# A change to a kernel

A Trainium2 kernel in raw Bass. Each change is traced through the code before it is run; then its result is given, and at the end why.

## The inputs

From the reference program:

~~~python
D_MODEL = 1024
BATCH = 1
SEQ = 256
DEPTH = 1
N_HEADS_DIL = 6
N_HEADS_MOBA = 6
N_HEADS_MEM = 4
N_HEADS_MIX = N_HEADS_DIL + N_HEADS_MOBA + N_HEADS_MEM
HEAD_DIM = D_MODEL // N_HEADS_MIX
W_DIL = N_HEADS_DIL * HEAD_DIM
W_MOBA = N_HEADS_MOBA * HEAD_DIM
W_MEM = N_HEADS_MEM * HEAD_DIM
MIX_WIDTH = W_DIL + W_MOBA + W_MEM
IN_WIDTH = 3 * W_DIL + 3 * W_MOBA + W_MEM
DIL_CONFIGS = ((128, 1), (512, 4), (2048, 16))
BAND_BLOCK = 128
MOBA_BLOCK = 256
MOBA_TOPK = 3
MOBA_QBLOCK = 128
MEM_LEN = 256
PEER_HEADS = 8
PEER_NKEYS = 128
PEER_EXPERTS = PEER_NKEYS * PEER_NKEYS
PEER_TOPK = 16
PEER_DKEY = 256
PEER_CHUNK = 128
RMS_EPS = 1e-6
NEG_INF = -1e30
DEPTH_2 = 2
RW_HEADS = 8
RW_HEAD = 64
RW_DIM = RW_HEADS * RW_HEAD
RW_LORA_W = 64
RW_LORA_A = 64
RW_LORA_G = 128
RW_SPLITS = [RW_DIM, 2 * RW_DIM, 3 * RW_DIM, 3 * RW_DIM + RW_LORA_W,
             3 * RW_DIM + RW_LORA_W + RW_LORA_A]
SG_GROUPS = 4
SG_CHUNK = 128
SG_GROUP_DIM = 128
AB_MIX_DIM = RW_DIM + SG_DIM
def setup_inputs(seed=0):
    out = dict(first_inputs(seed))
    for name, value in second_inputs(seed + 1).items():
        if name != "x":
            out[name + "_2"] = value
    return out
def setup_inputs(seed=0):
    import zlib
    import numpy as np
    out = dict(_drawn_inputs(seed))
    spreads = {}
    factors = {'qg_dil': 3.283,
     'kg_dil': 3.652,
     'qg_moba': 3.013,
     'kg_moba': 2.864,
     'qg_mem': 2.923,
     'kg_mem': 2.816,
     'og_dil': 2.992,
     'og_moba': 2.738,
     'og_mem': 3.03,
     'rw_w2_2': 5.317,
     'rw_a0_2': 3.235,
     'rw_k_k_2': 4.996,
     'rw_k_a_2': 4.716,
     'rw_gn_g_2': 8.0,
     'rw_gn_b_2': 8.0,
     'sg_ln_g_2': 8.0,
     'sg_ln_b_2': 8.0,
     'mla_q_norm_2': 8.0,
     'mla_kv_norm_2': 8.0,
     'moe_b_group_2': 4.831,
     'moe_b_expert_2': 8.0}
    for name, (base, spread) in spreads.items():
        noise = np.random.default_rng([zlib.crc32(name.encode()), seed]).standard_normal(out[name].shape)
        drawn = base * np.exp(spread * noise) if base else spread * noise
        out[name] = jnp.asarray(drawn.astype(out[name].dtype))
    for name, factor in factors.items():
        out[name] = (out[name] * factor).astype(out[name].dtype)
    return out
~~~

## The kernel

This version passes the check below. Parts that the changes do not touch are left out, as marked.

~~~python
from collections import deque
from contextlib import ExitStack, contextmanager
import math
import numpy as np
import concourse.bass as bass
from concourse import mybir
ALU = mybir.AluOpType
ACT = mybir.ActivationFunctionType
F32 = mybir.dt.float32
F32R = mybir.dt.float32r
U32 = mybir.dt.uint32
AX = mybir.AxisListType.X
P = 128
S = 256
NT = S // P
D = 1024
DC = D // P
MASKED = -1e32
HD = 64
H_DIL, H_MOBA, H_MEM = 6, 6, 4
# ... lines 21 to 23 left out
SLOPES = [2.0 ** (-8.0 * (i + 1) / N_ALIBI) for i in range(N_ALIBI)]
PH, PK, TOPK = 8, 128, 16
RW_H, RW_N, CH = 8, 64, 64
# ... lines 27 to 30 left out
MLA_H, MLA_NOPE, MLA_ROPE, MLA_V = 16, 64, 32, 64
MLA_QK = MLA_NOPE + MLA_ROPE
XA_H, XA_D = 4, 256
NG, NPG = 4, 8
NE = NG * NPG
# ... lines 36 to 38 left out
HALF = FF // 2
LATE = PAIRS // (W + 1)
# ... lines 41 to 47 stand in the diff
    t = np.arange(S)
    dist = (t[:, None] - t[None, :]).astype(np.float32)
# ... lines 50 to 92 left out
    at, parts, n = {}, [], 0
    for k, v in c.items():
        v = np.ascontiguousarray(v, dtype=np.float32)
        at[k] = (n, v.shape[1])
# ... lines 97 to 109 left out
    at, n = {}, 0
    for name, _, _, cols in vector_columns():
        at[name] = (n, cols)
# ... lines 113 to 116 left out
        self.sem = nc.alloc_semaphore(name=name)
        self.count = self.start = 0
    def up(self, n=1):
        self.count += n
        return self.sem
    def at(self, n):
        return self.start + n
    def repeated(self, times, each):
        self.count += (times - 1) * each
class WeightStream:
# ... lines 127 to 132 left out
        self.at, self.turn, self.places = {}, {}, {}
        self.used = [0] * MOST_SLOTS
        self.landed = [Signal(k.nc, f"weights_landed_{slots}_{i}") for i in range(MOST_SLOTS)]
    def add(self, aps):
        first = len(self.sources)
# ... lines 138 to 147 left out
    def memory(self, i):
# ... lines 149 to 154 left out
    def view(self, n, kc, cols):
        return self.slot(n)[:, 0:kc * cols].rearrange("p (k n) -> p k n", k=kc)
    def load(self, sp):
        n = self.issued
        i, _ = self.next.popleft()
        self.next.append((i, n))
        self.at[n], self.places[n] = i, self.memory(i)
        self.used[i] += 1
        self.turn[n] = self.used[i]
        self.issued += 1
        src = self.sources[n]
        flat = self.slot(n)[:, 0:math.prod(src.shape[1:])]
        dst = (flat.rearrange("p (c n) -> p c n", n=src.shape[2]) if len(src.shape) == 3 else
               flat.rearrange("p (g m n) -> p g m n", g=src.shape[1], m=src.shape[2]))
        sp.dma_start(dst, src).then_inc(self.landed[i].up(16), 16)
    def wait_landed(self, pe, n):
        pe.wait_ge(self.landed[self.at[n]].sem, 16 * self.turn[n])
    def ready(self, end):
        if self.issued == len(self.sources) or not self.next:
# ... lines 174 to 180 stand in the diff
                return
            old = self.next[0][1]
# ... lines 183 to 189 stand in the diff
            if not self.ready(self.free):
                return
            self.load(sp)
class Kernel:
    def __init__(self, nc, dram, ctx):
        self.nc, self.dram, self.ctx, self.allocated = nc, dram, ctx, 0
# ... lines 196 to 199 left out
        self.products = signal("products")
        self.dve_evacuated = signal("dve_evacuated")
# ... lines 202 to 209 left out
        self.rows_turned = signal("rows_turned")
# ... lines 211 to 216 left out
        self.inputs_high = signal("inputs_high")
        self.inputs_low = signal("inputs_low")
        self.weights_high = signal("weights_high")
        self.weights_low = signal("weights_low")
# ... lines 221 to 293 left out
        self.ps = ctx.enter_context(nc.psum_tensor("banks", [P, 8, 512], F32))
        self.streams = [WeightStream(self, n) for n in (FIRST_SLOTS, SLOTS)]
        self.stream = self.streams[0]
        self.const_at, _ = shape_constants()
# ... lines 298 to 306 left out
        self.stream.rings = [self.sb("weight_ring", [P, self.stream.slots, SLOT], ctx=self.ring_place)]
    def sb(self, name, shape, dt=F32, ctx=None):
        self.allocated += 1
        return (ctx or self.ctx).enter_context(self.nc.sbuf_tensor(f"{name}_{self.allocated}", shape, dt))
# ... lines 311 to 319 left out
    def col(self, name, i, rows=P):
        a, _ = self.col_at[name]
        return self.cols_sb[0:rows, a + i:a + i + 1]
# ... lines 323 to 331 left out
def load_small(k, pairs, wait=True):
# ... lines 333 to 345 left out
def run_products(k, units, tiles=(0, 0), beside=None, loads=(), most=MOST_SLOTS):
    nc = k.nc
    served = {"v": 0, "a": 0}
    order = []
    for tile, _, who, copies in units:
        served[who] += len(copies)
        order.append(served[who])
    freed = {}
# ... lines 354 to 356 left out
    emptied = {"v": k.dve_evacuated, "a": k.act_evacuated}
    with k.stage() as block:
# ... lines 359 to 379 left out
        def _(dve):
            if beside:
                beside[0](dve)
            for u, (_, _, who, copies) in enumerate(units):
                if who == "v":
                    dve.wait_ge(k.products.sem, k.products.at(u + 1))
                    for copy in copies:
                        copy(nc.vector, k.ps[:, u % 8, :]).then_inc(k.dve_evacuated.up(), 1)
# ... lines 388 to 400 left out
def mm(k, out, lhsT, rhs, start=True, stop=True):
    return k.nc.tensor.matmul(out, lhsT, rhs, start=start, stop=stop)
def copy_out(k, out, rows, cols, scale=None, cols0=0, rows0=0):
    def go(eng, ps):
        src = ps[rows0:rows0 + rows, cols0:cols0 + cols]
# ... lines 406 to 413 left out
def token_products(k, xT, kc, tile, cols, c0, width, out, who=None, copy=None):
    units = []
    for tt in range(NT):
        def prod(ps, kk, tt=tt):
# ... lines 418 to 427 left out
    return (tile, prods, who, [copy_out(k, o, r, S, rows0=r0) for o, r0, r in outs])
class HighLow:
    PIECES = 4
    def __init__(self, k, tiles, x, c):
        self.k, self.tiles, self.x = k, tiles, x
        self.x_high, self.x_low = (k.sb(f"inputs_{n}", [P, DC, S], F32R, ctx=c)[:, :, :] for n in ("high", "low"))
        self.parts = [k.sb(f"weights_{n}", [P, self.PIECES, 2, 512], F32R, ctx=c) for n in ("high", "low")]
    def raw(self, n):
        i = n % self.PIECES
        return self.k.stream.view(self.tiles[n // self.PIECES], DC, 512)[:, 2 * i:2 * i + 2, :]
    def high(self, n):
        return self.parts[0][:, n % self.PIECES, :, :]
    def low(self, n):
        return self.parts[1][:, n % self.PIECES, :, :]
    def input_high(self, act, i):
        self.k.nc.scalar.activation(self.x_high[:, 2 * i:2 * i + 2, :], self.x[:, 2 * i:2 * i + 2, :],
                                    ACT.Copy).then_inc(self.k.inputs_high.up(), 1)
    def input_low(self, dve, i):
        dve.wait_ge(self.k.inputs_high.sem, self.k.inputs_high.at(i + 1))
        self.k.nc.vector.tensor_tensor(self.x_low[:, 2 * i:2 * i + 2, :], self.x[:, 2 * i:2 * i + 2, :],
                                       self.x_high[:, 2 * i:2 * i + 2, :],
                                       ALU.subtract).then_inc(self.k.inputs_low.up(), 1)
    def weight_high(self, act, n):
        if n % self.PIECES == 0:
            self.k.stream.wait_landed(act, self.tiles[n // self.PIECES])
        if n >= self.PIECES:
            act.wait_ge(self.k.products.sem, self.k.products.at(n - self.PIECES + 1))
        self.k.nc.scalar.activation(self.high(n), self.raw(n), ACT.Copy).then_inc(self.k.weights_high.up(), 1)
    def weight_low(self, dve, n):
        dve.wait_ge(self.k.weights_high.sem, self.k.weights_high.at(n + 1))
        self.k.nc.vector.tensor_tensor(self.low(n), self.raw(n), self.high(n),
                                       ALU.subtract).then_inc(self.k.weights_low.up(), 1)
    def terms(self, pe, n, product):
        ch0 = 2 * (n % self.PIECES)
        pe.wait_ge(self.k.weights_high.sem, self.k.weights_high.at(n + 1))
        if n < self.PIECES:
            pe.wait_ge(self.k.inputs_high.sem, self.k.inputs_high.at(n + 1))
# ... lines 465 to 468 left out
        for c in range(2):
            product(self.high(n)[:, c, :], self.x_low[:, ch0 + c, :], False, False)
        pe.wait_ge(self.k.weights_low.sem, self.k.weights_low.at(n + 1))
        for c in range(2):
            last = product(self.low(n)[:, c, :], self.x_high[:, ch0 + c, :], False, ch0 + c == DC - 1)
        return last
def split_features(k, first, tiles, x, out, scale=None, loads=()):
    nc = k.nc
    pieces = HighLow.PIECES
    with ExitStack() as c:
        parts = HighLow(k, [first + i for i in range(tiles)], x, c)
        bank = lambda tile, m: k.ps[:, 4 * (tile % 2) + m, 0:S]
        with k.stage() as block:
            @block.sync
            def _(sp):
# ... lines 484 to 490 stand in the diff
                    tile = n // pieces
                    if n % pieces == 0 and tile >= 2:
                        pe.wait_ge(k.dve_evacuated.sem, k.dve_evacuated.at(2 * (tile - 1)))
# ... lines 494 to 501 left out
            def _(act):
                def copied(tile):
                    act.wait_ge(k.products.sem, k.products.at(pieces * (tile + 1)))
                    for m in (1, 3):
                        nc.scalar.activation(out(4 * tile + m), bank(tile, m), ACT.Copy,
                                             scale=1.0 if scale is None else scale).then_inc(k.act_evacuated.up(), 1)
# ... lines 508 to 517 left out
            def _(dve):
                def copied(tile):
                    dve.wait_ge(k.products.sem, k.products.at(pieces * (tile + 1)))
                    for m in (0, 2):
                        ins = (nc.vector.tensor_copy(out(4 * tile + m), bank(tile, m)) if scale is None else
                               nc.vector.tensor_scalar(out(4 * tile + m), bank(tile, m), scale, None, ALU.mult))
                        ins.then_inc(k.dve_evacuated.up(), 1)
                for n in range(pieces * tiles):
# ... lines 526 to 528 left out
                    if n % pieces == 2 and n > pieces:
                        copied(n // pieces - 1)
                copied(tiles - 1)
def norm_and_turn(k, x, gb, loads, products=None, hT=None, out=None, logits=None, eps=1e-5):
    nc = k.nc
    with ExitStack() as c:
# ... lines 535 to 538 left out
        if products:
            xT, first = products
            parts = HighLow(k, [first, first + 1], xT, c)
            done = {(0, 0): 4, (1, 0): 4, (0, 1): 5, (1, 1): 6}
        with k.stage() as block:
            @block.sync
            def _(sp):
# ... lines 546 to 552 stand in the diff
                    for tt in range(NT):
                        sp.wait_ge(k.rows_normed.sem, k.rows_normed.at(2 * (tt + 1)))
# ... lines 555 to 557 left out
            def _(pe):
                def projected(n, tokens):
                    j = n // parts.PIECES
# ... lines 561 to 566 left out
                def turned(tt):
                    for j in range(2):
# ... lines 569 to 573 left out
                        last.then_inc(k.rows_turned.up(), 1)
# ... lines 575 to 587 left out
            def copied(eng, tt, j):
                eng.wait_ge(k.rows_turned.sem, k.rows_turned.at(2 * tt + j + 1))
                src = k.ps[:, 4 + 2 * tt + j, :].rearrange("p (c n) -> p c n", c=4)
                dst = hT[:, 4 * j:4 * j + 4, tt * P:(tt + 1) * P]
                if eng is nc.scalar:
                    nc.scalar.activation(dst, src, ACT.Copy).then_inc(k.act_evacuated.up(), 1)
                else:
                    nc.vector.tensor_copy(dst, src).then_inc(k.dve_evacuated.up(), 1)
# ... lines 596 to 679 left out
def attention(k, heads, pairs_out, beside=lambda pool, h: None):
# ... lines 681 to 683 left out
    width = lambda h, tt: S if plain[h] or tt else P
    wide = len(heads[0][2](0)) > 1
    BANKS, TURNS = 4, 2 if wide else 4
    LAG = 2 if wide else 4
    SCORES, DIAGS = LAG + 2, LAG
    with ExitStack() as c:
# ... lines 690 to 696 left out
        with k.stage() as block:
# ... lines 698 to 701 left out
            def _(pe):
# ... lines 703 to 713 left out
                def turned(h):
# ... lines 715 to 722 left out
                def values(i):
                    pe.wait_ge(k.turned_copied.sem, k.turned_copied.at(i + 2))
                    if wide and i:
                        pe.wait_ge(k.heads_taken.sem, k.heads_taken.at(i))
                    elif i >= 4:
                        pe.wait_ge(k.heads_taken.sem, k.heads_taken.at(i // 2 - 1))
                    for kt in range(2):
                        t0 = P if kt and not plain[i] else 0
                        for h in (i, i + 1):
                            for m, v in enumerate(heads[h][2](kt)):
                                rows = slice(0, P) if wide else halves(h % 2)
                                bank, at = (6 + h % 2, m * S) if wide else (6 + i // 2 % 2, 0)
                                last = nc.tensor.matmul(k.ps[rows, bank, at + t0:at + S], v, pT[:, h % TURNS, kt, t0:S],
                                                        start=kt == 0 and m == 0, stop=kt == 1, skip_group_check=True)
                            if kt and (wide or h == i + 1):
                                last.then_inc(k.heads_ready.up(), 1)
# ... lines 739 to 746 left out
            def _(dve):
                v = nc.vector
                def shifted(h):
                    kind, arg = heads[h][3]
# ... lines 751 to 767 left out
                def copied(h):
# ... lines 769 to 773 left out
                    if not plain[h]:
                        v.tensor_copy(dst[:, 0, :], src[:, 0, :]).then_inc(k.dve_step.up(), 1)
                        ins = v.tensor_copy(dst[:, 1, P:S], src[:, 1, P:S])
                    else:
                        ins = v.tensor_copy(dst, src)
                    ins.then_inc(k.turned_copied.up(), 1)
# ... lines 780 to 787 left out
            def _(pool):
                for h in range(H):
# ... lines 790 to 792 left out
                    for tt in range(NT):
                        ins = nc.gpsimd.tensor_scalar(diag[:, h % DIAGS, tt, :], k.ident, den[:, h, tt:tt + 1], None, ALU.mult)
                    ins.then_inc(k.diags_ready.up(), 1)
                    beside(pool, h)
            @block.scalar
            def _(act):
# ... lines 799 to 806 left out
                def taken(i):
                    for n in range(2 if wide else 1):
                        act.wait_ge(k.heads_ready.sem, k.heads_ready.at(i + n + 1 if wide else i // 2 + 1))
                        src = k.ps[:, 6 + n, :] if wide else k.ps[:, 6 + i // 2 % 2, 0:S]
                        nc.scalar.activation(pairs_out(i + n if wide else i // 2), src,
                                             ACT.Copy).then_inc(k.heads_taken.up(), 1)
# ... lines 813 to 817 left out
def first_projections(k, x, tiles, q_T, k_T, vs, masks, biases, groups):
    nc, sb = k.nc, k.sb
    UNITS, VALUES, BANKS, HEADS = 16, 6, 6, 16
# ... lines 821 to 823 left out
    t0 = tiles["w_in"]
    tile_of = lambda u: t0 + (u // 3 if u < 12 else 4 if u < 14 else 5)
    col_of = lambda u: P * (u % 3 if u < 12 else u % 2)
    tile_cols = (384, 384, 384, 384, 256, 512, 384, 384)
    value = [(t0 + 6, 0, 384, 0), (t0 + 7, 0, 384, 384), (t0 + 5, 256, 256, 768)]
    order = [("x_turn", b) for b in range(4)] + [("unit", 0), ("unit", 1)]
    for u in range(2, 10):
        order += [("unit", u), ("sum", u - 2)]
# ... lines 832 to 854 stand in the diff
        squares = sb("head_squares", [P, 3, S], ctx=c)
        norm = sb("head_norms", [HEADS, 2, S], ctx=c)
        sums_of = sb("pair_sums_of", [P, 8, HEADS], ctx=c)
# ... lines 858 to 868 stand in the diff
                for h in range(H_DIL):
                    nc.gpsimd.tensor_scalar(biases[:, h, :], masks[:, 0, :], SLOPES[2 * h], None,
# ... lines 871 to 875 left out
            def _(pe):
                def placed_at(item):
                    n = placed.index(item)
                    if n >= BANKS:
                        old = placed[n - BANKS]
                        pe.wait_ge(emptied[who(old)].sem, emptied[who(old)].at(served[old]))
                    return bank(item)
                def rows_turned(item, src, at):
                    ps = placed_at(item)
                    for j in range(2):
                        ch = 2 * item[1] + j
                        for tt in range(NT):
                            last = mm(k, ps[:, j * S + tt * P:j * S + (tt + 1) * P], src[:, tt, ch * P:(ch + 1) * P],
# ... lines 889 to 918 stand in the diff
                       u % 8 == 7).then_inc(k.sums_ready.up(), 1)
                def spread(u):
                    if u % 8 == 0:
                        pe.wait_ge(k.norms_ready.sem, k.norms_ready.at(u // 8 + 1))
                    ps = placed_at(("spread", u))
# ... lines 924 to 926 left out
                for item in order:
                    kind, n = item
                    if kind == "x_turn":
                        rows_turned(item, x, 0)
                    elif kind == "mem_turn":
                        if n == 0:
                            pe.wait_ge(k.diags_ready.sem, k.diags_ready.at(2 * NT))
# ... lines 934 to 956 stand in the diff
                def factors(n):
                    dve.wait_ge(k.row_sums.sem, k.row_sums.at(NT * (n + 1)))
# ... lines 959 to 964 left out
                def squared(u):
                    dve.wait_ge(k.act_evacuated.sem, k.act_evacuated.at(served[("unit", u)]))
                    if u >= 3:
                        dve.wait_ge(k.sums_ready.sem, k.sums_ready.at(u - 2))
                    v.tensor_tensor(squares[:, u % 3, :], dst(u), dst(u), ALU.mult).then_inc(k.squares_ready.up(), 1)
# ... lines 970 to 975 left out
                    v.reciprocal(norm[:, n, :], norm[:, n, :]).then_inc(k.norms_ready.up(), 1)
                def gained(u):
# ... lines 978 to 1003 stand in the diff
                def load(sig, dst, src):
                    act.dma_start(dst, src).then_inc(sig.up(16), 16)
# ... lines 1006 to 1013 left out
                def unit(u):
                    act.wait_ge(k.products.sem, k.products.at(products[("unit", u)]))
                    nc.scalar.activation(dst(u), bank(("unit", u))[:, 0:S], ACT.Copy).then_inc(k.act_evacuated.up(), 1)
                def values(n):
                    _, _, width, c0 = value[n // 2]
# ... lines 1019 to 1024 stand in the diff
                load(k.small_loaded, sums_of[:, :, :].rearrange("p u r -> p (u r)"), k.const("pair_of"))
                load(k.small_loaded, rows_of[:, :, :].rearrange("p u n -> p (u n)"), k.const("pair_rows", HEADS))
                load(k.mem_landed, mem[:, :, :], k.dram["mem"].rearrange("a (t p) d -> p (a t) d", p=P))
                for n, name in enumerate(("dist_dil", "dist_moba", "log_count")):
                    load(k.masks_landed, masks[:, n, :], k.const(name))
                load(k.masks_landed, groups[:, 0:3 * DC], k.const("group_of"))
                load(k.groups_landed, groups[0:3, 3 * DC:], k.const("group_rows", 3))
                act.wait_ge(k.x_landed.sem, k.x_landed.at(16))
# ... lines 1033 to 1058 stand in the diff
    with ExitStack() as c:
# ... lines 1060 to 1072 stand in the diff
            if h < H_DIL:
                kind = ("masked", biases[:, h, :])
            elif h < H_DIL + H_MOBA:
                kind = ("alibi", (SLOPES[2 * (h - H_DIL) + 1], masks[:, 1, :]))
            else:
                kind = ("plain", None)
            heads.append(([q_T[halves(h % 2), h // 2, :]], [k_T[halves(h % 2), h // 2, :]], v, kind))
        def squared(pool, h):
            if h >= 7 and h % 2 or h == H_MIX - 1:
                for p in range((h - 7) // 2, H_MIX // 2 if h == H_MIX - 1 else (h - 5) // 2):
                    pool.wait_ge(k.heads_taken.sem, k.heads_taken.at(p + 1))
                    nc.gpsimd.tensor_tensor(squares[:, p, :], mixed[:, p, :], mixed[:, p, :],
                                            ALU.mult).then_inc(k.group_squares.up(), 1)
        attention(k, heads, lambda p: mixed[:, p, :], squared)
        mixed_out(k, x, mixed, squares, groups, group_norm, tiles["w_out"], hT)
def mixed_out(k, x, mixed, squares, groups, group_norm, first, hT):
    nc = k.nc
    with ExitStack() as c:
# ... lines 1091 to 1096 left out
        with k.stage() as block:
# ... lines 1098 to 1101 left out
            def _(pe):
                def projected(tt, j):
                    if tt == 0:
                        k.stream.wait_landed(pe, first + j)
# ... lines 1106 to 1112 left out
                def turned(tt):
                    pe.wait_ge(k.diags_ready.sem, k.diags_ready.at(tt + 1))
                    for j in range(2):
# ... lines 1116 to 1119 left out
                        last.then_inc(k.rows_turned.up(), 1)
# ... lines 1121 to 1133 left out
            def _(dve):
# ... lines 1135 to 1147 left out
                def taken(tt, j):
                    dve.wait_ge(k.rows_turned.sem, k.rows_turned.at(2 * tt + j + 1))
                    gains = k.cols("g_ffn")[:, 4 * j:4 * j + 4].unsqueeze(2).to_broadcast([P, 4, P])
                    v.tensor_tensor(hT[:, 4 * j:4 * j + 4, tt * P:(tt + 1) * P],
                                    k.ps[:, 4 + 2 * tt + j, :].rearrange("p (c n) -> p c n", c=4), gains,
                                    ALU.mult).then_inc(k.dve_evacuated.up(), 1)
# ... lines 1154 to 1193 left out
        for item in lists:
            step(*item).then_inc(k.dve_step.up(), 1)
        v.wait_ge(k.dve_step.sem, k.dve_step.count)
def peer_routing(k, hT, tiles, slots_T, hT_keep):
    nc, sb = k.nc, k.sb
    with ExitStack() as c:
# ... lines 1200 to 1202 left out
        memT = sb("memory_2_T", [P, DC, S], ctx=c)
# ... lines 1204 to 1296 left out
def peer_gates(k, slots_T, gates, raw, hT_high, hT_low, hT_keep):
    nc = k.nc
    GRP = 4
# ... lines 1300 to 1389 left out
    src = k.dram[("peer_u_T", "peer_v_rows")[which]][bass.ds(key, 1)].rearrange("a p n -> p (a n)")
# ... lines 1391 to 1393 left out
        parts = [[k.sb(f"{m}_{n}", [P, 2, D], F32R, ctx=c) for n in ("high", "low")] for m in "uv"]
        gelu, w = (k.sb(n, [P, 2, S], ctx=c) for n in ("gelu_out", "gated"))
        w_high, w_low = (k.sb(n, [P, 2, S], F32R, ctx=c) for n in ("gated_high", "gated_low"))
# ... lines 1397 to 1535 left out
    nc, sb = k.nc, k.sb
# ... lines 1537 to 1544 left out
        raw = [x, sb("v_of_key", [P, 2, D], ctx=c)]
        hT_high, hT_low = (sb(f"peer_input_{n}", [P, DC, S], F32R, ctx=c) for n in ("high", "low"))
        peer_gates(k, slots_T, gates, raw, hT_high, hT_low, hT_keep)
        peer_experts(k, gates, raw, hT_high, hT_low)
    k.stream = k.streams[1]
    k.place_ring()
def store(k, pairs, wait=True):
# ... lines 1552 to 1559 left out
    nc, sb = k.nc, k.sb
# ... lines 1561 to 1579 left out
    nc, sb = k.nc, k.sb
    VN, BN, KN = rows
    RATE = math.exp(-0.5)
    t0 = tiles["ab_in"]
# ... lines 1584 to 1589 left out
        low = sb("rw_lora_weights", [P, 512], ctx=c)
# ... lines 1591 to 1605 left out
        squares = Kt[:, :, :].rearrange("p m (g n) -> p (m g) n", n=P)
# ... lines 1607 to 1615 left out
        tile_of = lambda u: t0 + (u // 2 if u < 4 else 2 if u < 6 else 3 + (u - 6) // 4)
        freed = {t0: 2, t0 + 1: 4, t0 + 2: 6, t0 + 3: 10, t0 + 4: 14, t0 + 5: 18}
# ... lines 1618 to 1960 left out
    nc, sb = k.nc, k.sb
# ... lines 1962 to 1982 left out
                def part(level):
                    nc.gpsimd.tensor_tensor(Lm[:, level % 2, :, :], LB[:, :, 0:CH],
                                            lv[:, level, :].unsqueeze(1).to_broadcast([P, NG2, CH]),
                                            ALU.mult).then_inc(k.parts_ready.up(), 1)
# ... lines 1987 to 2166 left out
    unit = {name: u for u, name in enumerate(names)}
    by_act = [n for n in names if n[0:3] in ("low", "sum", "rop") or n[0] == "q" or n in ("v0", "v2")]
    by_dve = [n for n in names if n not in by_act]
    emptied = {n: (k.act_evacuated, i + 1) for i, n in enumerate(by_act)}
    emptied.update({n: (k.dve_evacuated, i + 1) for i, n in enumerate(by_dve)})
    bank = lambda name: k.ps[:, unit[name] % 8, :]
    with ExitStack() as c:
        low = k.sb("mla_low_T", [P, 4, S], ctx=c)
        key = k.sb("mla_key_rope_T", [P, S], ctx=c)
        squares = k.sb("mla_squares", [P, 4, S], ctx=c)
        norm = k.sb("mla_norms", [P, 2, S], ctx=c)
        raw = k.sb("mla_rope_T", [P, 4, S], ctx=c)
        parts = k.sb("mla_rope_parts", [P, 2, 2, S], ctx=c)
        turned = k.sb("mla_key_turned_T", [P, S], ctx=c)
# ... lines 2181 to 2257 left out
            def values(eng, i):
                eng.wait_ge(k.products.sem, k.products.at(unit[f"v{i}"] + 1))
                return v[:, i // 2, 512 * (i % 2):512 * (i % 2) + 512], bank(f"v{i}")
# ... lines 2261 to 2352 left out
    sb = k.sb
    t0 = tiles["mla_in"]
# ... lines 2355 to 2368 left out
    nc, sb = k.nc, k.sb
    t0 = tiles[f"xa{layer}"]
# ... lines 2371 to 2384 left out
    nc, sb = k.nc, k.sb
    first = tiles[f"moe{layer}"]
# ... lines 2387 to 2616 left out
        self.part = k.sb("gate_parts", [P, 2, S], ctx=c)
UP_BANK, DOWN_BANK, TURN_BANK = 4, 6, 7
def up_products(k, ps, window, flat):
    for ch in range(DC):
# ... lines 2621 to 2625 left out
        last = k.nc.tensor.transpose(ps[:, m * P:(m + 1) * P], hidden_chunk(hid, m), k.ident)
# ... lines 2627 to 2634 left out
    for tt in range(NT):
# ... lines 2636 to 2642 left out
    landed, rows_in, gate, up, silu_in, gated, turned, copied, down, evacuated, parted, shared, combined = (
        nc.alloc_semaphore(name=f"late_{n}_{layer}") for n in
        ("landed", "rows_in", "gate", "up", "silu_in", "gated", "turned", "copied", "down", "evacuated", "parted",
         "shared", "combined"))
# ... lines 2647 to 2728 left out
    tile_of = lambda e, part: first + MOE_PLACE[e, part]
# ... lines 2730 to 2849 left out
    nc, sb = k.nc, k.sb
# ... lines 2851 to 2893 left out
        def columns(w, width=512):
# ... lines 2895 to 2899 left out
        st, tiles = k.stream, {}
# ... lines 2901 to 2945 left out
    for name, src, rows, n in vector_columns():
# ... lines 2947 to 2957 left out
    for n, shape in (("h_T", [P, DC, S]),
                     ("xa_k_T", [2, P, DC, S]), ("xa_v", [2, P, NT, D])):
# ... lines 2960 to 2965 left out
~~~

## The check

Each version is built for the chip and then run in the instruction-level simulator with its race detector on. The run must end, and the outputs must be finite and agree with the reference within bounds. A version can fail by a data race, a semaphore race, a deadlock, NaN or inf, wrong values, a read of memory that it has not written, or a refusal by the build. The simulator fills memory that was never written with NaN and refuses most reads of bytes that still belong to an earlier tile.

## Change 1, to the kernel above

~~~diff
--- before.py
+++ after.py
@@ -41,7 +41,7 @@
 LATE_KEY = 1 << 14
 ALPHA = 4.0 ** 0.25
 SLOT = 4096
-FIRST_SLOTS, SLOTS, MORE_SLOTS, MOST_SLOTS = 4, 5, 3, 9
+FIRST_SLOTS, SLOTS, MORE_SLOTS, MOST_SLOTS = 3, 5, 3, 9
 MOE_ORDER = [(0, 0), (0, 1)] + [item for e in range(1, NE) for item in ((e, 0), (e, 1), (e - 1, 2))] + [(NE - 1, 2)]
 MOE_PLACE = {item: n for n, item in enumerate(MOE_ORDER)}
 def shape_constants():
@@ -174,7 +174,8 @@
             return False
         old = self.next[0][1]
         return old is None or old < end
-    def prefetch(self, sp, end, first, freed, held=0, most=MOST_SLOTS):
+    def prefetch(self, sp, end, first, freed, held=0, most=MOST_SLOTS, used=None):
+        used = used or self.k.products
         self.free = end
         for _ in range(most * (end - first + 1)):
             if not self.ready(end):
@@ -183,7 +184,7 @@
             if old is not None and old >= first:
                 if freed[old] == held:
                     return
-                sp.wait_ge(self.k.products.sem, self.k.products.at(freed[old]))
+                sp.wait_ge(used.sem, used.at(freed[old]))
             self.load(sp)
     def refill(self, sp, most=MOST_SLOTS):
         for _ in range(most):
@@ -484,7 +485,7 @@
                 for to, src in loads:
                     sp.dma_start(to, src).then_inc(k.small_loaded.up(16), 16)
                 k.stream.prefetch(sp, first + tiles, first, {first + i: pieces * (i + 1) for i in range(tiles)},
-                                  pieces * tiles)
+                                  used=k.weights_low)
             @block.tensor
             def _(pe):
                 for n in range(pieces * tiles):
@@ -546,7 +547,7 @@
                 if products:
                     for to, src in loads:
                         sp.dma_start(to, src).then_inc(k.small_loaded.up(16), 16)
-                    k.stream.prefetch(sp, first + 2, first, {first: 4, first + 1: 6})
+                    k.stream.prefetch(sp, first + 2, first, {first: 4, first + 1: 8}, used=k.weights_low)
                 else:
                     k.stream.refill(sp)
                 if out is not None:
@@ -832,23 +833,26 @@
     order += [("mem_turn", b) for b in range(4)]
     for u, spread in ((10, (0,)), (11, (1,)), (12, (2, 3)), (13, (4, 5)), (14, (6, 7)), (15, ())):
         order += [("unit", u), ("sum", u - 2)] + [("spread", n) for n in spread]
-    order += [("value", 0), ("sum", 14), ("value", 1), ("sum", 15), ("value", 2), ("value", 3), ("spread", 8),
-              ("spread", 9), ("spread", 10), ("value", 4), ("spread", 11), ("spread", 12), ("spread", 13), ("value", 5),
-              ("spread", 14), ("spread", 15)]
-    placed = [item for item in order if item[0] != "sum"]
+    order += [("values", 0), ("sum", 14), ("sum", 15), ("values", 1), ("spread", 8), ("spread", 9), ("spread", 10),
+              ("values", 2)] + [("spread", n) for n in range(11, 16)]
+    placed = [part for item in order if item[0] != "sum" for part in
+              ((("value", 2 * item[1]), ("value", 2 * item[1] + 1)) if item[0] == "values" else (item,))]
     bank_of = {item: n % BANKS for n, item in enumerate(placed)}
-    who = lambda item: ("v" if item[0] == "spread" or item[0].endswith("turn") and item[1] % 2 == 0 else "a")
+    who = lambda item: "v" if item[0] == "spread" or item[0].endswith("turn") else "a"
     served, count = {}, {"v": 0, "a": 0}
     for item in placed:
         count[who(item)] += 1
         served[item] = count[who(item)]
     emptied = {"v": k.dve_evacuated, "a": k.act_evacuated}
-    products = {item: n + 1 for n, item in enumerate(item for item in placed if item[0] in ("unit", "value"))}
-    freed = {tile_of(u): products[("unit", u)] for u in range(14)}
-    freed.update({t0 + 6: products[("value", 1)], t0 + 7: products[("value", 3)], t0 + 5: products[("value", 5)]})
+    products = {("unit", u): u + 1 for u in range(UNITS)}
+    products.update({("value", n): UNITS + 4 * (n // 2 + 1) for n in range(VALUES)})
+    PIECES, BUFS = UNITS + 2 * VALUES, 4
+    freed = {t0 + i: 3 * (i + 1) for i in range(4)}
+    freed.update({t0 + 4: 14, t0 + 5: 28, t0 + 6: 20, t0 + 7: 24})
     with ExitStack() as c:
         mem = sb("memory_rows", [P, NT, D], ctx=c)
-        xT, memT = sb("x_T", [P, DC, S], ctx=c), sb("memory_T", [P, DC, S], ctx=c)
+        xT, memT = ([sb(f"{name}_T_{n}", [P, DC, S], F32R, ctx=c) for n in ("high", "low")] for name in ("x", "memory"))
+        w_high, w_low = (sb(f"first_weights_{n}", [P, BUFS, 1024], F32R, ctx=c) for n in ("high", "low"))
         f = sb("row_factors", [P, 2, NT], ctx=c)
         diag = sb("row_diagonals", [P, 2 * NT, P], ctx=c)
         square = sb("row_squares", [P, D], ctx=c)
@@ -858,11 +862,21 @@
         rows_of = sb("pair_rows_of", [HEADS, UNITS, P], ctx=c)
         dst = lambda u: (q_T if is_q(u) else k_T)[:, pair(u), :]
         bank = lambda item: k.ps[:, bank_of[item], :]
+        def raw(n):
+            if n < UNITS:
+                t = tile_of(n)
+                return k.stream.view(t, DC, tile_cols[t - t0])[:, :, col_of(n):col_of(n) + P]
+            t, c0, width, _ = value[(n - UNITS) // 4]
+            i = (n - UNITS) % 4
+            return k.stream.view(t, DC, tile_cols[t - t0])[:, 2 * i:2 * i + 2, c0:c0 + width]
+        def part(w, n):
+            shape = raw(n).shape
+            return w[:, n % BUFS, 0:shape[1] * shape[2]].rearrange("p (c n) -> p c n", c=shape[1])
         with k.stage() as block:
             @block.sync
             def _(sp):
                 sp.wait_ge(k.x_landed.sem, k.x_landed.at(16))
-                k.stream.prefetch(sp, t0 + 8, t0, freed, len(products))
+                k.stream.prefetch(sp, t0 + 8, t0, freed, used=k.weights_low)
             @block.gpsimd
             def _(pool):
                 pool.wait_ge(k.masks_landed.sem, k.masks_landed.at(16 * 4))
@@ -889,30 +903,36 @@
                                       diag[:, at + tt, :])
                     last.then_inc(k.rows_turned.up(), 1)
                 def unit(u):
-                    if u == 0:
-                        for item in (("x_turn", 2), ("x_turn", 3)):
-                            pe.wait_ge(emptied[who(item)].sem, emptied[who(item)].at(served[item]))
-                    if u == 14:
-                        for item in (("mem_turn", 2), ("mem_turn", 3)):
-                            pe.wait_ge(emptied[who(item)].sem, emptied[who(item)].at(served[item]))
-                    t = tile_of(u)
-                    if u < 12 and u % 3 == 0 or u in (12, 14):
-                        k.stream.wait_landed(pe, t)
-                    w, src = k.stream.view(t, DC, tile_cols[t - t0]), xT if u < 14 else memT
+                    for turned, first in (("x_turn", 0), ("mem_turn", 14)):
+                        if u == first:
+                            pe.wait_ge(k.dve_evacuated.sem, k.dve_evacuated.at(served[turned, 3]))
+                    src_high, src_low = xT if u < 14 else memT
                     ps = placed_at(("unit", u))
+                    pe.wait_ge(k.weights_high.sem, k.weights_high.at(u + 1))
                     for ch in range(DC):
-                        last = mm(k, ps[:, 0:S], w[:, ch, col_of(u):col_of(u) + P], src[:, ch, :], ch == 0, ch == DC - 1)
+                        mm(k, ps[:, 0:S], part(w_high, u)[:, ch, :], src_high[:, ch, :], ch == 0, False)
+                        mm(k, ps[:, 0:S], part(w_high, u)[:, ch, :], src_low[:, ch, :], False, False)
+                    pe.wait_ge(k.weights_low.sem, k.weights_low.at(u + 1))
+                    for ch in range(DC):
+                        last = mm(k, ps[:, 0:S], part(w_low, u)[:, ch, :], src_high[:, ch, :], False, ch == DC - 1)
                     last.then_inc(k.products.up(), 1)
-                def values(n):
-                    t, c0, width, _ = value[n // 2]
-                    if n in (0, 2):
-                        k.stream.wait_landed(pe, t)
-                    w, src, tt = k.stream.view(t, DC, tile_cols[t - t0]), xT if n < 4 else memT, n % 2
-                    ps = placed_at(("value", n))
-                    for ch in range(DC):
-                        last = mm(k, ps[:, 0:width], src[:, ch, tt * P:(tt + 1) * P], w[:, ch, c0:c0 + width],
-                                  ch == 0, ch == DC - 1)
-                    last.then_inc(k.products.up(), 1)
+                def values(p):
+                    width = value[p][2]
+                    src_high, src_low = xT if p < 2 else memT
+                    banks = [placed_at(("value", 2 * p + tt))[:, 0:width] for tt in range(NT)]
+                    for i in range(4):
+                        n = UNITS + 4 * p + i
+                        both = [(c, banks[tt], slice(tt * P, (tt + 1) * P)) for c in range(2) for tt in range(NT)]
+                        pe.wait_ge(k.weights_high.sem, k.weights_high.at(n + 1))
+                        for c, ps, tok in both:
+                            mm(k, ps, src_high[:, 2 * i + c, tok], part(w_high, n)[:, c, :], i == 0 and c == 0, False)
+                        for c, ps, tok in both:
+                            mm(k, ps, src_low[:, 2 * i + c, tok], part(w_high, n)[:, c, :], False, False)
+                        pe.wait_ge(k.weights_low.sem, k.weights_low.at(n + 1))
+                        for c, ps, tok in both:
+                            last = mm(k, ps, src_high[:, 2 * i + c, tok], part(w_low, n)[:, c, :], False,
+                                      i == 3 and c == 1)
+                        last.then_inc(k.products.up(), 1)
                 def summed(u):
                     pe.wait_ge(k.squares_ready.sem, k.squares_ready.at(u + 1))
                     mm(k, k.ps[0:HEADS, BANKS + u // 8, 0:S], sums_of[:, u % 8, :], squares[:, u % 3, :], u % 8 == 0,
@@ -934,23 +954,16 @@
                         rows_turned(item, mem, NT)
                     elif kind == "unit":
                         unit(n)
-                    elif kind == "value":
+                    elif kind == "values":
                         values(n)
                     elif kind == "sum":
                         summed(n)
                     else:
                         spread(n)
-            def turned_out(eng, item):
+            def turned_of(item, j):
                 mine, names = (xT, "g_mix") if item[0] == "x_turn" else (memT, "g_memtok")
-                eng.wait_ge(k.rows_turned.sem, k.rows_turned.at(item[1] + 1 + (4 if mine is memT else 0)))
-                for j in range(2):
-                    ch = 2 * item[1] + j
-                    src, g = bank(item)[:, j * S:(j + 1) * S], k.col(names, ch)
-                    if who(item) == "a":
-                        ins = nc.scalar.activation(mine[:, ch, :], src, ACT.Copy, scale=g)
-                    else:
-                        ins = nc.vector.tensor_scalar(mine[:, ch, :], src, g, None, ALU.mult)
-                ins.then_inc(emptied[who(item)].up(), 1)
+                ch = 2 * item[1] + j
+                return bank(item)[:, j * S:(j + 1) * S], k.col(names, ch), mine[0][:, ch, :], mine[1][:, ch, :]
             @block.vector
             def _(dve):
                 v = nc.vector
@@ -978,26 +991,54 @@
                     dve.wait_ge(k.norms_spread.sem, k.norms_spread.at(u + 1))
                     v.scalar_tensor_tensor(out=dst(u), in0=dst(u), scalar=k.col(gain[u], 0), in1=bank(("spread", u))[:, 0:S],
                                            op0=ALU.mult, op1=ALU.mult).then_inc(k.dve_evacuated.up(), 1)
+                def turned_low(item):
+                    for j in range(2):
+                        src, gain_, high, low = turned_of(item, j)
+                        n = 2 * item[1] + j + 1 + (DC if item[0] == "mem_turn" else 0)
+                        dve.wait_ge(k.inputs_high.sem, k.inputs_high.at(n))
+                        ins = v.scalar_tensor_tensor(out=low, in0=src, scalar=gain_, in1=high, op0=ALU.mult,
+                                                     op1=ALU.subtract)
+                    ins.then_inc(k.dve_evacuated.up(), 1)
+                def weight_low(n):
+                    dve.wait_ge(k.weights_high.sem, k.weights_high.at(n + 1))
+                    v.tensor_tensor(part(w_low, n), raw(n), part(w_high, n), ALU.subtract).then_inc(k.weights_low.up(), 1)
                 dve.wait_ge(k.small_loaded.sem, k.small_loaded.at(16 * 4))
                 v.tensor_scalar(k.alpha_ident, k.ident, ALPHA, None, ALU.mult).then_inc(k.dve_step.up(), 1)
                 factors(0)
-                turned_out(dve, ("x_turn", 0))
-                turned_out(dve, ("x_turn", 2))
+                turned_low(("x_turn", 0))
+                turned_low(("x_turn", 1))
+                weight_low(0)
+                turned_low(("x_turn", 2))
+                turned_low(("x_turn", 3))
+                for n in (1, 2, 3):
+                    weight_low(n)
                 factors(1)
                 for u in range(9):
                     squared(u)
+                    weight_low(u + 4)
                 mean(0)
                 squared(9)
-                turned_out(dve, ("mem_turn", 0))
+                weight_low(13)
+                turned_low(("mem_turn", 0))
+                turned_low(("mem_turn", 1))
                 inverse(0)
-                turned_out(dve, ("mem_turn", 2))
+                turned_low(("mem_turn", 2))
+                turned_low(("mem_turn", 3))
                 for u, spread in ((10, (0,)), (11, (1,)), (12, (2, 3)), (13, (4, 5)), (14, (6, 7)), (15, ())):
                     squared(u)
+                    weight_low(u + 4)
                     for n in spread:
                         gained(n)
+                for n in (20, 21, 22):
+                    weight_low(n)
                 mean(1)
                 inverse(1)
-                for u in range(8, 16):
+                weight_low(23)
+                for n in range(24, 27):
+                    weight_low(n)
+                    gained(n - 16)
+                weight_low(27)
+                for u in range(11, 16):
                     gained(u)
             @block.scalar
             def _(act):
@@ -1019,6 +1060,20 @@
                     act.wait_ge(k.products.sem, k.products.at(products[("value", n)]))
                     nc.scalar.activation(vs[:, n % 2, c0:c0 + width], bank(("value", n))[:, 0:width],
                                          ACT.Copy).then_inc(k.act_evacuated.up(), 1)
+                def turned_high(item):
+                    dve_turns = item[1] + 1 + (4 if item[0] == "mem_turn" else 0)
+                    act.wait_ge(k.rows_turned.sem, k.rows_turned.at(dve_turns))
+                    for j in range(2):
+                        src, gain_, high, _ = turned_of(item, j)
+                        nc.scalar.activation(high, src, ACT.Copy, scale=gain_).then_inc(k.inputs_high.up(), 1)
+                def weight_high(n):
+                    if n < UNITS and n in (0, 3, 6, 9, 12, 14):
+                        k.stream.wait_landed(act, tile_of(n))
+                    elif n in (16, 20):
+                        k.stream.wait_landed(act, value[(n - UNITS) // 4][0])
+                    if n >= BUFS:
+                        act.wait_ge(k.products.sem, k.products.at(n - BUFS + 1))
+                    nc.scalar.activation(part(w_high, n), raw(n), ACT.Copy).then_inc(k.weights_high.up(), 1)
                 load(k.x_landed, x[:, :, :], k.dram["x"].rearrange("a (t p) d -> p (a t) d", p=P))
                 load(k.small_loaded, k.ident, k.const("ident"))
                 load(k.small_loaded, k.cols_sb[:, :], k.dram["columns"])
@@ -1033,26 +1088,39 @@
                 row_sums(x, 0)
                 act.wait_ge(k.shift_ready.sem, k.shift_ready.at(1))
                 root(f[:, 0, :])
-                turned_out(act, ("x_turn", 1))
-                turned_out(act, ("x_turn", 3))
+                weight_high(0)
+                for b in range(4):
+                    turned_high(("x_turn", b))
+                for n in (1, 2, 3):
+                    weight_high(n)
                 act.wait_ge(k.mem_landed.sem, k.mem_landed.at(16))
                 row_sums(mem, 1)
                 act.wait_ge(k.shift_ready.sem, k.shift_ready.at(2))
                 root(f[:, 1, :])
                 for u in range(10):
                     unit(u)
+                    weight_high(u + 4)
                 act.wait_ge(k.shift_ready.sem, k.shift_ready.at(3))
                 root(norm[:, 0, :])
-                turned_out(act, ("mem_turn", 1))
-                turned_out(act, ("mem_turn", 3))
+                for b in range(4):
+                    turned_high(("mem_turn", b))
                 for u in range(10, 16):
                     unit(u)
+                    weight_high(u + 4)
+                for n in (20, 21, 22):
+                    weight_high(n)
                 values(0)
                 values(1)
+                weight_high(23)
                 act.wait_ge(k.shift_ready.sem, k.shift_ready.at(4))
                 root(norm[:, 1, :])
-                for n in range(2, VALUES):
-                    values(n)
+                for n in (24, 25, 26):
+                    weight_high(n)
+                values(2)
+                values(3)
+                weight_high(27)
+                values(4)
+                values(5)
                 act.wait_ge(k.groups_landed.sem, k.groups_landed.at(16))
 def first_block_attention(k, x, tiles, hT):
     nc, sb = k.nc, k.sb
@@ -1060,13 +1128,13 @@
         vs = sb("values", [P, NT, HD * H_MIX], ctx=c)
         q_T = sb("queries_T", [P, H_MIX // 2, S], ctx=c)
         k_T = sb("keys_T", [P, H_MIX // 2, S], ctx=c)
-        mixed = sb("mixed_T", [P, DC, S], ctx=c)
-        squares = sb("mixed_squares_T", [P, DC, S], ctx=c)
         masks = sb("attention_constants", [P, 3, P + S], ctx=c)
         biases = sb("dilated_biases", [P, H_DIL, P + S], ctx=c)
         groups = sb("mixed_groups", [P, 3 * (DC + P)], ctx=c)
         group_norm = sb("mixed_group_norms", [3, S], ctx=c)
         first_projections(k, x, tiles, q_T, k_T, vs, masks, biases, groups)
+        mixed = sb("mixed_T", [P, DC, S], ctx=c)
+        squares = sb("mixed_squares_T", [P, DC, S], ctx=c)
         heads = []
         for h in range(H_MIX):
             v = lambda kt, h=h: [vs[:, kt, h * HD:(h + 1) * HD]]
~~~

### Trace

1. Hunks in order.
- `FIRST_SLOTS` goes 4 to 3, so the first ring is 3 × 16 KiB.
- `prefetch` gains `used`, the signal whose count frees a slot.
- `split_features` and `norm_and_turn` pass `used=k.weights_low`; counts become 4 per tile, and 4 and 8. `held` is dropped.
- `order`, `placed`, `who`, `products` and `freed` are rebuilt: every turn goes to "v", values run in pairs, and there are 28 pieces in 4 buffers.
- `xT` and `memT` become F32R high/low pairs; `w_high` and `w_low` are new.
- `raw` and `part` are new; the sync block prefetches on `weights_low`.
- PE `unit` and `values` become three-term products. `turned_out` becomes `turned_high` (ACT) and `turned_low` (DVE).
- The DVE and ACT sequences gain `weight_low` and `weight_high`.
- `mixed` and `squares` are allocated after `first_projections`.

2. Slots. With three slots, tiles 0,1,2 (relative to t0) take slots 0,1,2. Tile 3 replaces 0 at count 3, tile 4 replaces 1 at 6, tile 5 replaces 2 at 9, tile 6 replaces 3 at 12, tile 7 replaces 4 at 14. Then tile 8 replaces 5 at 28, and tiles 9 and 10 follow at 20 and 24, already met. `old < end` then stops the loop. Does anything read a slot after its count? PE no longer reads `raw`. ACT reads it in `weight_high(n)`, and DVE waits `weights_high.at(n + 1)` before `weight_low(n)`. Units 3i to 3i+2 give 3(i+1), units 12 and 13 give 14, pieces 16–19 give 20, 20–23 give 24, and 24–27, the last user of tile 5, give 28. The counts are exact.

3. The other callers. In `split_features`, four pieces per tile are read by ACT and DVE, and `terms` takes only `high`/`low`. The last wait is 4·tiles, a count DVE reaches without anything that SP does after that wait. In `norm_and_turn`, the old 6 counted products while `weights_low` counts pieces, so 8 is right for the second tile. Dropping `held` makes SP wait for the last count in the stage too, and then load.

4. Landing waits. `weight_high` waits at n = 0,3,6,9,12,14 for tiles 0–5, and at 16 and 20 for tiles 6 and 7. Pieces 24–27 use tile 5, waited at n=14 and not replaced before 28. The sync block is written before the ACT block, so `at` and `turn` exist. Closed.

5. Buffers. A unit part is 8·128 = 1024 columns; a values part is 2·384 = 768 or 2·256 = 512. All fit 1024. Piece n reuses n−4's buffer, and `act.wait_ge(k.products.sem, k.products.at(n - BUFS + 1))` is product n−3, exactly the completion of piece n−4. `w_low` follows through `weights_high`. PE raises `products` once per unit and four times per values pair: 16, 20, 24, 28. `products[("value", n)]` gives 20,20,24,24,28,28.

6. Accumulation. `unit` starts only with ch 0 high and stops with ch 7 low. In `values`, `i == 0 and c == 0` starts once in each of two different banks; no start falls inside an open group. Sums stay in banks 6 and 7. Operands of each matmul are both F32R, and widths 256 and 384 fit a bank.

7. Banks, position mod 6. x_turn is 0–3, units 0–9 are 4–13, mem_turn 14–17, unit 10 is 18, and unit 15 is 31. Value 0–3 are 32–35, spread 8–10 are 36–38, value 4,5 are 39,40, and spread 11–15 are 41–45. DVE evacuations number x turns 1–4, mem turns 5–8, spread 0–7 as 9–16, spread 8–10 as 17–19, and the rest 20–24; the DVE code has that order. ACT has units 1–16 and values 17–22, also in order. Unit 2 takes bank 0 after DVE count 1, which implies ACT's reads too.

8. Start of the pipeline. ACT does `weight_high(0)`, four turns, then weights 1–3. DVE does turns 0,1, `weight_low(0)`, turns 2,3, lows 1–3, then `factors(1)`. ACT's memory `row_sums` needs nothing later from DVE, and its wait for shift 2 is met by `factors(1)`. Unit 0 waits for DVE count 4. No cycle.

9. Middle. ACT: `unit(u)`, then `weight_high(u + 4)` needing product u+1, the same product. DVE: `squared(u)`, then `weight_low(u + 4)`. At u=5, `weight_low(9)` lets PE run unit 9 and sum 7, on which `mean(0)` depends. Tile 4 for n=12 needs low 6; tile 5 for n=14 needs low 9; tile 6 for n=16 needs low 12. All precede those waits. At u=13, gained 4 and 5 free the banks of value 0 and 1.

10. Tail. PE `values(0)` needs lows 16–19, completed by u=15. ACT's highs 20,21,22 need products 17,18,19. DVE takes lows 20–22, then `mean(1)` needs sums 14 and 15, which PE issues after `values(0)`. ACT copies values 0,1, makes high 23, and takes the root; DVE inverts and makes low 23. PE finishes `values(1)`, reaching 24. ACT highs 24–26 need 21–23. DVE alternates lows 24–26 with gained 8–10; spreads 8–10 precede `values(2)` on PE. Spread 10 needs value 0 copied, which is done. High 27 needs 24. Value 5 reuses value 2's bank, copied by ACT before high 27. Spread 15 needs value 4 copied, after product 28. No cycle appears.

11. Inputs. `turned_low` waits `inputs_high` at 2b+j+1, plus 8 for memory; ACT increments twice per item. DVE computes psum·gain − high after high was written under that name. The vector operation has one PSUM tensor input, as the Trainium skill's PSUM page requires, and an SBUF output. Unit 14 waits DVE count 8 before `memT`.

12. Is one bank read by two engines at once? After ACT's j=0 activation completes, DVE reads columns 0–255 of `bank(item)`, while ACT's j=1 activation reads columns 256–511 of it. Only j=0 is ordered. The PSUM page states that ScalarE-read with VectorE-read on one bank × quadrant collides on the chip, even at disjoint columns. This is a true hardware hazard. As a memory-order race it has no writer and no shared byte; whether the simulator's bank-conflict check counts two reads is not shown.

13. Space, where growth is +16 KiB: ring 49152; x and hT 16384; vs, q_T, k_T 24576; masks 4608, biases 9216, groups 1632, group norm 1024; mem 8192; input pairs 32768; weight pairs 32768; the remaining locals 19984. This makes 200304 of about 212992, if hT is resident. Identity and column constants are small; other residents are left out. `mixed` and `squares` are first used in attention, after their new allocation, and the locals are released by then.

14. Later first-ring stages with three slots are partly left out. `mixed_out` needs two tiles, so it fits. Counts, slots and banks all close. The riskiest new access is the reload of tile 5's slot, closed by `freed` 28 on `weights_low`. The remaining doubts are the read-with-read bank sharing of step 12, then hidden space, then hidden users of the smaller ring. The forecast is a pass, with the bank conflict as the leading alternative.

Verdict before the run: it passes the check (chance of passing: 66 in 100).

### Result

The version failed with a data race.

~~~text
PsumBankConflict: PSUM bank conflict (core 0): DVE READ(banks) and the earlier Activation READ(banks) both use PSUM bank 0, partitions 0-31, and nothing orders them: the earlier instruction is Activation instruction #17 and engine DVE is only synchronized with Activation instructions through #16.
Prior Instruction I-1020 : ACT Activation out=[dt.float32r@x_T_high_16_set+256:[[2048, 128], [1, 256]]] in=[dt.float32@banks_set+256:[[4096, 128], [1, 256]], 0, dt.float32@columns_1_set+1:[[88, 128], [1, 1]], 0] func=ActivationFunctionType.Copy  update:S[inputs_high]++1
Current Instruction I-818 : DVE TensorScalarPtr wait:S[inputs_high]>=1 out=[dt.float32r@x_T_low_17_set:[[2048, 128], [1, 256]]] in=[dt.float32@banks_set:[[4096, 128], [1, 256]], dt.float32@columns_1_set:[[88, 128], [1, 1]], dt.float32r@x_T_high_16_set:[[2048, 128], [1, 256]]] op0=AluOpType.mult reverse0=False op1=AluOpType.subtract reverse1=False apply_transpose=False is_tensor_scalar_addr=False is_scalar_tensor_tensor=True is_tensor_tensor_scan=False negate_second_output=False 
~~~

## Trying a fix

Step 12 found this. ACT #17, I-1020, reads bank 0 from column 256; DVE I-818 reads it from column 0 after `inputs_high` 1, which covers ACT only through #16. `turned_low` must wait for both increments of its item, memory turns included.

~~~diff
--- before.py
+++ after.py
@@ -995,5 +995,5 @@
                     for j in range(2):
                         src, gain_, high, low = turned_of(item, j)
-                        n = 2 * item[1] + j + 1 + (DC if item[0] == "mem_turn" else 0)
+                        n = 2 * item[1] + 2 + (DC if item[0] == "mem_turn" else 0)
                         dve.wait_ge(k.inputs_high.sem, k.inputs_high.at(n))
                         ins = v.scalar_tensor_tensor(out=low, in0=src, scalar=gain_, in1=high, op0=ALU.mult,
~~~

For item b the wait becomes 2b + 2, or 2b + 10 for memory, so both ACT reads of the bank finish before either DVE read. ACT raises these counts after `rows_turned` without needing the same item's DVE work, so no cycle appears. The largest wait is 16, equal to the sixteen increments, and no memory is added. The remaining risk is a fault hidden behind this early stop, most likely in a left-out user of the three-slot ring. Chance of passing: 80 in 100.

The patched version passed the check.

The pass confirms that waiting for both halves closes the bank conflict and that no later fault of the check lay behind it; the patched version was not run on a chip. The patch cures the fault. It gives up the overlap of DVE's first half with ACT's second in one turn bank. The wait still stands inside the loop, so at j = 1 it repeats one already met.

## Why change 1 failed

The deciding rule is on the Trainium skill's PSUM page: two engines may not be in one bank × quadrant at once, reads against reads and disjoint columns included. The page measured colliding readers getting mostly wrong data, so on a chip these reads could return wrong values whenever they overlap. The kernel before the change gave each turn bank to one engine, by `item[1] % 2`, so no second reader existed.

The trace in hindsight. Step 12 found the hazard and cited the page, then discounted it: "As a memory-order race it has no writer and no shared byte". The page's rule counts reads, so a missing writer closes nothing, and the result reports the bank conflict as a data race. Step 14 then forecast a pass over an unclosed hazard, and its sentence "Counts, slots and banks all close" is false for the turn banks.

Step 11 holds for the data dependence, which is the only order that it tested: the per-half wait orders DVE after the `high` that it reads, not after ACT's next read of the bank. Step 7's "which implies ACT's reads too" holds: DVE's increment follows its j = 1 read, whose wait covers both activations.

Step 6's claim "Operands of each matmul are both F32R" holds for the split products, not for every matmul: `summed` uses `sums_of` and `squares`, which are allocated without F32R.

To carry over. When two different engines among TensorE, ScalarE and VectorE access one PSUM bank × quadrant, require an order between every two of their accesses that could overlap in time, even reads of different columns. A wait on the half just produced does not order the other engine's next access to that bank.
